# A change to a kernel

A Trainium2 kernel in raw Bass. Each change is traced through the code before it is run; then its result is given, and at the end why.

## The inputs

From the reference program:

~~~python
D_MODEL = 1024
BATCH = 1
SEQ = 512
DEPTH = 2
DEC_BATCH = 8
DEC_SEQ = 1
PAST_LEN = 1024
PAGE_SIZE = 128
N_EVEN = (DEPTH + 1) // 2
N_ODD = DEPTH // 2
D_CONV = D_MODEL // 2
CONV_W = 3
N_HEADS_B = 8
HEAD_DIM_B = (D_MODEL // 2) // N_HEADS_B
D_ATT = N_HEADS_B * HEAD_DIM_B
DILATED_PAIRS = ((128, 1), (512, 4), (2048, 16))
WINDOW_MAX = max(w for w, _ in DILATED_PAIRS)
ATT_BLOCK = 128
NEG_INF = -1e30
POOL_WINDOWS = (2, 4, 8, 16)
POOL_GROUP = D_MODEL // len(POOL_WINDOWS)
POOL_STATE = max(POOL_WINDOWS) - 1
PEER_HEADS = 8
PEER_QDIM = 256
PEER_HALF = PEER_QDIM // 2
N_KEYS = 128
N_EXPERTS = N_KEYS * N_KEYS
PEER_TOPK = 16
PEER_CHUNK = 256
NORM_EPS = 1e-6
kernel_name = 'hybrid_conv_dilated_pool_peer_step'
_drawn_inputs = setup_inputs
def setup_inputs(seed: int = 0) -> dict:
    key = jax.random.key(seed)
    ks = jax.random.split(key, 20)
    f32 = jnp.float32
    wb = min(WINDOW_MAX, PAST_LEN)
    def nrm(k, shape, scale):
        return jax.random.normal(k, shape, f32) * scale
    return {
        'x_prompt': nrm(ks[0], (BATCH, SEQ, D_MODEL), 1.0),
        'x_sample': nrm(ks[1], (DEC_BATCH, DEC_SEQ, D_MODEL), 1.0),
        'state_conv': nrm(ks[2], (N_EVEN, DEC_BATCH, CONV_W - 1, D_CONV), 1.0),
        'state_win_k': nrm(ks[3], (N_EVEN, DEC_BATCH, wb, N_HEADS_B, HEAD_DIM_B), 1.0),
        'state_win_v': nrm(ks[4], (N_EVEN, DEC_BATCH, wb, N_HEADS_B, HEAD_DIM_B), 1.0),
        'state_pool': nrm(ks[5], (N_ODD, DEC_BATCH, POOL_STATE, D_MODEL), 1.0),
        'norm_mix': 1.0 + nrm(ks[6], (DEPTH, D_MODEL), 0.1),
        'w_in_ab': nrm(ks[7], (N_EVEN, D_MODEL, 3 * D_CONV + 3 * D_ATT), D_MODEL ** -0.5),
        'conv_w': nrm(ks[8], (N_EVEN, CONV_W, D_CONV), 0.5),
        'w_out_ab': nrm(ks[9], (N_EVEN, D_CONV + D_ATT, D_MODEL), (D_CONV + D_ATT) ** -0.5),
        'pool_w': nrm(ks[10], (N_ODD, len(POOL_WINDOWS), POOL_GROUP, POOL_GROUP), POOL_GROUP ** -0.5),
        'pool_b': nrm(ks[11], (N_ODD, len(POOL_WINDOWS), POOL_GROUP), 0.01),
        'pool_scale': 1.0 + nrm(ks[12], (N_ODD, D_MODEL), 0.1),
        'norm_ffn': 1.0 + nrm(ks[13], (DEPTH, D_MODEL), 0.1),
        'peer_wq': nrm(ks[14], (DEPTH, D_MODEL, PEER_HEADS * PEER_QDIM), D_MODEL ** -0.5),
        'peer_subkeys': nrm(ks[15], (DEPTH, PEER_HEADS, 2, N_KEYS, PEER_HALF), PEER_HALF ** -0.5),
        'peer_u': nrm(ks[16], (DEPTH, N_EXPERTS, D_MODEL), D_MODEL ** -0.5),
        'peer_v': nrm(ks[17], (DEPTH, N_EXPERTS, D_MODEL), 0.2),
        'norm_final': 1.0 + nrm(ks[18], (D_MODEL,), 0.1),
    }
def setup_inputs(seed=0):
    import zlib
    import numpy as np
    out = dict(_drawn_inputs(seed))
    spreads = {}
    factors = {'pool_b': 6.141}
    for name, (base, spread) in spreads.items():
        noise = np.random.default_rng([zlib.crc32(name.encode()), seed]).standard_normal(out[name].shape)
        drawn = base * np.exp(spread * noise) if base else spread * noise
        out[name] = __import__('jax').numpy.asarray(drawn.astype(out[name].dtype))
    for name, factor in factors.items():
        out[name] = (out[name] * factor).astype(out[name].dtype)
    return out
~~~

## The kernel

This version passes the check below. Parts that the changes do not touch are left out, as marked.

~~~python
import concourse.bass as bass
from concourse import mybir
from concourse.alu_op_type import AluOpType as ALU
from contextlib import ExitStack
import math
f32 = mybir.dt.float32
u32 = mybir.dt.uint32
i32 = mybir.dt.int32
ACT = mybir.ActivationFunctionType
AX = mybir.AxisListType
P = 128
D = 1024
KD = D // P
SEQ = 512
T = SEQ // P
B = 8
L = 2
NH = 8
HD = 64
# ... lines 20 to 22 left out
PH = 8
HC = 2 * PH
NK = 128
NE = NK * NK
TOP = 16
# ... lines 28 to 32 left out
GW = D // NG
PS = max(POOL_W) - 1
WC = P
NW = 3
BT = T // 2
# ... lines 38 to 47 stand in the diff
LOW = PH * B
SAMPLE_ROWS = 65
LOC = (P, P, SAMPLE_ROWS)
TASKS = T * PH + 1
NORMS = ((1, 2, 0), (1, 2, 0), (3, 4), (3, 4), (1, 2), (1, 2), (3, 4, 0), (3, 4, 0), (1,), (2,), (3,), (4,), (0,))
FINAL = 8
def has_sample(l, b):
    return (l, b) in ((0, 0), (1, 1))
def pieces(l, b):
    out = []
    e = 4 * l + 2 * b
    def norm(e):
        out.extend([(("squares", e), 2), (("normed", e), 2)])
# ... lines 61 to 99 left out
        for half in range(2):
# ... lines 101 to 125 left out
        for half in range(2):
# ... lines 127 to 148 left out
    for hc in range(HC):
        if hc + 1 < HC:
            out.append((("q", l, b, hc + 1), 2.8))
        out.append((("sc", l, b, hc), 0.2))
# ... lines 153 to 155 left out
def opening():
    todo = pieces(0, 0)
    n = [piece for piece, _ in todo].index(("sc", 0, 0, EARLY - 1)) + 1
    return [piece for piece, _ in todo[:n]], todo[n:]
AHEAD = TOP // 2
HALF = TOP // 2
def searched_at(task):
    return (task - 1) * TOP - AHEAD
def agenda():
    found = {}
    def spread(todo, start, end):
        scale = (end - start) / sum(n for _, n in todo)
        at = float(start)
# ... lines 169 to 177 stand in the diff
        spread(todo[n:], queries, end)
    for at, todo in found.items():
# ... lines 180 to 194 stand in the diff
    return tau % TASKS == T * PH
def steps(tau):
    return PAIRS if is_sample(tau) else TOP
def first(tau):
    return tau * TOP - tau // TASKS * (TOP - PAIRS)
def places(tau, k):
    n = TOP // steps(tau)
    return range(k * n, (k + 1) * n)
def jobs_of(piece):
    kind = piece[0]
    if kind in ("hT", "p", "v", "kn", "wo", "wt", "skT", "pp", "pps", "pl", "q", "sc"):
        return [piece]
    if kind == "small":
        return [("conv_state",), ("conv_w",)]
# ... lines 209 to 224 left out
    if kind == "weights":
        return [("ssT",), ("spT",)]
    return []
def all_pieces():
    return [piece for l in range(L) for b in range(2) for piece, _ in pieces(l, b)]
def chunk_list():
    return [piece for piece in all_pieces() if piece[0] in ("p", "v", "wo", "q")]
def psum_jobs():
    names = [job for piece in all_pieces() for job in jobs_of(piece)]
    cut = names.index(("hT", 3, 0, 0))
    uses, jobs = [0] * NB, {}
    at = -1
    for i, name in enumerate(names):
        at = (at + 1) % (NB if i < cut else NB - 1)
        jobs[name] = (at, uses[at])
# ... lines 240 to 246 stand in the diff
    ctx = ExitStack()
    with ctx:
        def sb(name, shape, dt=f32):
            return ctx.enter_context(nc.sbuf_tensor(name, shape, dt))
        def sem(name):
            return ctx.enter_context(nc.semaphore(name))
        X = sb("X", [P, T + 1, D])
        H = sb("H", [P, (T + 1) * D])
# ... lines 255 to 268 stand in the diff
        POOL_CUR = sb("POOL_CUR", [P, NG, P])
        POOL_PREV = sb("POOL_PREV", [P, NG, P])
        POOL_FIRST = sb("POOL_FIRST", [P, NG, P])
        POOL_STATE_M = sb("POOL_STATE_M", [P, NG, B])
        POOL_NEW_M = sb("POOL_NEW_M", [P, NG, B])
        diag = sb("diag", [P, DIAGS, P])
        sel_b = sb("sel_b", [P, B])
        pidx = sb("pidx", [P, PAIRS], u32)
        pex = sb("pex", [P, PAIRS])
# ... lines 278 to 300 left out
        cs = sb("cs", [P, SETS, TOP])
        ncs = sb("ncs", [P, SETS])
        idx = sb("idx", [P, SETS, TOP], u32)
        ex = sb("ex", [P, SETS, TOP])
        exsum = sb("exsum", [P, SETS])
        rsum = sb("rsum", [P, 2])
# ... lines 307 to 314 stand in the diff
        masked = (RING[:, 3 * KV:3 * KV + DA], prod[:, 0:DA])
        o = 3 * KV + DA
        sk_nat0 = RING[:, o:o + HC * P].rearrange("p (h d) -> p h d", h=HC)
        o += HC * P
        q_s, k_s, v_s, unew = (RING[:, o + n * DA:o + (n + 1) * DA] for n in range(4))
        o += 4 * DA
        conv_rows = RING[0:3 * CA, o:o + P]
        conv_st_rows = RING[0:2 * B, o + P:o + P + DA]
        o += P + DA
        c_s, u_s, qT_s, kT_s = (RING[:, o + n * CA * B:o + (n + 1) * CA * B].rearrange("p (c b) -> p c b", c=CA)
                                for n in range(4))
        o += 4 * CA * B
        conv_st = RING[:, o:o + 2 * CA * B].rearrange("p (c b j) -> p c b j", c=CA, b=B)
        UW = BN + 2
# ... lines 329 to 334 left out
        S = H[:, 3 * D:4 * D].rearrange("p (a n) -> p a n", a=2)
# ... lines 336 to 343 left out
        poolw = KT[:, :, :].rearrange("p c n -> p (c n)").rearrange("p (g k n) -> p g k n", g=NG, k=2)
# ... lines 345 to 348 left out
        pstate = HTf[:, 0:D]
# ... lines 350 to 359 left out
        SP_ = SC[:, o:o + 2 * P + SAMPLE_ROWS]
        o += 2 * P + SAMPLE_ROWS
        SPT = SC[:, o:o + 3 * B * NH].rearrange("p (t n) -> p t n", t=3)
# ... lines 363 to 369 stand in the diff
        x2_loaded = sem("x2_loaded")
        g_loaded = sem("g_loaded")
        small_loaded = sem("small_loaded")
# ... lines 373 to 377 left out
        hrep_moved = sem("hrep_moved")
# ... lines 379 to 396 left out
        y_normed = sem("y_normed")
        k_scored = sem("k_scored")
        sy_done = sem("sy_done")
        sy_moved = sem("sy_moved")
# ... lines 401 to 416 stand in the diff
            return PSUM[:, JOBS[name][0], :]
        def wait_full(eng, name):
            b, use = JOBS[name]
            eng.wait_ge(bank_full[b], use + 1)
        def emptied(ins, name):
            ins.then_inc(bank_emptied[JOBS[name][0]], 1)
        def wait_emptied(eng, name):
            b, use = JOBS[name]
            eng.wait_ge(bank_emptied[b], use + 1)
        def task(l, i, h):
            return l * TASKS + i * PH + h
        def sample_task(l):
# ... lines 429 to 434 stand in the diff
            n = CHUNKS.index(piece)
            eng.wait_ge(w_loaded[n % NW], 16 * (n // NW + 1))
# ... lines 437 to 439 left out
        def _(sp):
# ... lines 441 to 444 left out
            def load_chunk(n):
# ... lines 446 to 448 left out
                elif piece[0] == "v":
                    src = w_in_ab[0, 5 * CA + piece[2]]
                elif piece[0] == "wo":
                    src = w_out_ab[0, piece[2]]
# ... lines 453 to 455 left out
            def load_norm(e):
# ... lines 457 to 459 left out
                sp.dma_start(G[:], src.to_broadcast([P, D])).then_inc(g_loaded, 16)
# ... lines 461 to 475 left out
            def front(piece):
# ... lines 477 to 509 left out
                if kind == "sc" and has_sample(*piece[1:3]) and piece[3] % 2 == 1:
                    h = piece[3] // 2
                    wait_emptied(sp, piece)
# ... lines 513 to 520 stand in the diff
                    sp.wait_ge(stored, stores[0])
                    sp.dma_start(sk_nat1, peer_subkeys[1]).then_inc(sk_loaded, 16)
                    sp.dma_start(poolw, pool_w[0]).then_inc(pool_loaded, 16)
                    sp.dma_start(pscale, pool_scale[0:1, :].to_broadcast([P, D])).then_inc(pool_loaded, 16)
                    sp.dma_start(pbias, pool_b.rearrange("o g n -> o (g n)").to_broadcast([P, D])).then_inc(pool_loaded, 16)
                if piece == ("squares", 6):
                    wait_full(sp, ("q", 1, 0, HC - 1))
                    sp.dma_start(pstate[0:B * PS, :], state_pool[0].rearrange("b j n -> (b j) n")).then_inc(state_loaded, 16)
# ... lines 529 to 534 stand in the diff
            sp.dma_start(X[0:B, 0, :], x_sample.rearrange("b s d -> (b s) d")).then_inc(x_loaded, 16)
            load_norm(0)
            for n in range(NW):
                load_chunk(n)
            sp.dma_start(conv_rows, conv_w[0].rearrange("i (c p) -> (i c) p", p=P)).then_inc(small_loaded, 16)
            sp.dma_start(conv_st_rows, state_conv[0].rearrange("b j n -> (b j) n")).then_inc(small_loaded, 16)
            sp.dma_start(sk_nat0, peer_subkeys[0]).then_inc(sk_loaded, 16)
# ... lines 542 to 548 left out
            for piece in all_pieces():
                front(piece)
            for t in range(T):
                sp.wait_ge(rows_normed, rows_by(FINAL + t))
                store(y_prompt[0, t * P:(t + 1) * P, :], Hv[:, t + 1, :])
            sp.wait_ge(rows_normed, rows_by(FINAL + T))
# ... lines 555 to 563 left out
        def _(pool):
            made = [0]
            def step(ins):
                made[0] += 1
                ins.then_inc(pool_consts, 1)
                pool.wait_ge(pool_consts, made[0])
# ... lines 570 to 593 left out
            for src, out in ((state_win_k, win_k_sample), (state_win_v, win_v_sample)):
                for b in range(B):
                    wait_full(pool, pace[n])
                    if n >= 2:
                        pool.wait_ge(cache_copied[n % 2], 16 * (n // 2))
                    pool.dma_start(out[0, b, 0:PAST - 1, :].rearrange("r n -> (r n)").rearrange("(a n) -> a n", a=P),
# ... lines 600 to 631 stand in the diff
            def open_bank(name):
                b, use = JOBS[name]
                assert use == sum(JOBS[other][0] == b for other in opened), name
                opened.append(name)
                if use:
                    pe.wait_ge(bank_emptied[b], use)
                return PSUM[:, b, :]
            def close_bank(ins, name):
                ins.then_inc(bank_full[JOBS[name][0]], 1)
            def transposes(name, width, pieces):
                out = open_bank(name)
                for n, src in enumerate(pieces):
                    rows, cols = src.shape
                    last = nc.tensor.transpose(out[0:cols, n * width:n * width + rows], src, ident[0:rows, 0:rows])
                close_bank(last, name)
            def chunks(row, n=4):
                return [row[:, c * P:(c + 1) * P] for c in range(n)]
# ... lines 649 to 677 left out
            def weighted(b, m):
# ... lines 679 to 681 left out
                if h == 0 and t >= 1:
                    pe.wait_ge(y_normed, t)
# ... lines 684 to 687 left out
                if h == NH - 1:
                    pe.wait_ge(y_normed, t + 1)
# ... lines 690 to 775 left out
            def front(piece):
# ... lines 777 to 840 left out
                if kind == "wt":
# ... lines 842 to 844 left out
                    at, n = (BN, B) if j == "s" else (j * P, P)
# ... lines 846 to 858 left out
                if kind == "pl":
                    pool_mapped(*piece[1:])
                if kind == "q":
                    l, b, hc = piece[1:]
                    if hc == 0:
# ... lines 864 to 867 left out
                if kind == "sc":
                    l, b, hc = piece[1:]
                    wait_emptied(pe, ("q", l, b, hc))
                    out = open_bank(piece)
                    for j in range(BT + has_sample(l, b)):
                        m = P if j < BT else B
# ... lines 874 to 917 stand in the diff
            def copy_out(name, out, src, scale=1.0):
                wait_full(act, name)
                emptied(nc.scalar.activation(out, src, ACT.Copy, scale=scale), name)
# ... lines 921 to 939 left out
            def front(piece):
# ... lines 941 to 952 left out
                if kind == "p" and piece[2] in "cqk":
                    b, k, c = piece[1:]
                    big, small, scale = {"c": (uT[:, c, 2:UW], c_s, 1.0), "q": (qT[:, c, :], qT_s, HD ** -0.5),
# ... lines 956 to 986 left out
                if kind == "weights":
# ... lines 988 to 995 left out
                if kind == "q":
                    l, b, hc = piece[1:]
                    if hc >= 2:
                        wait_full(act, ("sc", l, b, hc - 2))
                    w = HT_N if has_sample(l, b) else BN
                    copy_out(piece, qp[:, hc % 2, 0:w], bank(piece)[:, 0:w])
            def gates(par, tau):
# ... lines 1003 to 1039 stand in the diff
                    for place in places(tau, k):
                        between(tau, place)
            front(("squares", FINAL + T))
        @block.vector
        def _(dve):
            chain = {"n": 0}
            def step(ins):
                chain["n"] += 1
                ins.then_inc(dve_chain, 1)
                dve.wait_ge(dve_chain, chain["n"])
            V = nc.vector
            def squares(e):
                for s in NORMS[e]:
                    n = P if s else B
                    chain["n"] += 1
                    V.tensor_tensor_reduce(out=Hv[0:n, s, :], in0=X[0:n, s, :], in1=X[0:n, s, :], scale=1.0,
                                           scalar=0.0, op0=ALU.mult, op1=ALU.add,
                                           accum_out=ss[0:n, s:s + 1]).then_inc(dve_chain, 1)
                dve.wait_ge(dve_chain, chain["n"])
                V.tensor_scalar(ss[:], ss[:], 1.0 / D, EPS, ALU.mult, ALU.add).then_inc(squares_ready, 1)
            def normed_rows(e):
                dve.wait_ge(root_ready, e + 1)
                step(V.reciprocal(rstd[:], rstd[:]))
                dve.wait_ge(g_loaded, 16 * (min(e, FINAL) + 1))
                for s in NORMS[e]:
                    n = P if s else B
                    V.scalar_tensor_tensor(out=Hv[0:n, s, :], in0=X[0:n, s, :], scalar=rstd[0:n, s:s + 1],
                                           in1=G[0:n, :], op0=ALU.mult, op1=ALU.mult).then_inc(rows_normed, 1)
# ... lines 1068 to 1071 left out
            V.memset(RING[:, 0:2 * KV], 0.0).then_inc(kv_cleared, 1)
# ... lines 1073 to 1104 left out
            def sample_placed(l):
                for n in range(2):
                    dve.wait_ge(sample_moved[n], 16 * PH * (l + 1))
            def conv_consts():
# ... lines 1109 to 1111 left out
                wait_full(dve, ("conv_w",))
                emptied(V.tensor_copy(convw[:, :, :].rearrange("p i c -> p (i c)"), bank(("conv_w",))[:, 0:3 * CA]),
                        ("conv_w",))
                wait_emptied(dve, ("conv_state",))
                wait_emptied(dve, ("conv_w",))
# ... lines 1117 to 1153 left out
            def masked_scores(b, m):
# ... lines 1155 to 1163 left out
                V.tensor_scalar(negm[:, m % 2:m % 2 + 1], negm[:, m % 2:m % 2 + 1], -1.0, None, ALU.mult).then_inc(max_ready, 1)
            def counted(b, m):
# ... lines 1166 to 1169 left out
                V.tensor_tensor_reduce(out=S[:, m % 2, 0:n], in0=S[:, m % 2, 0:n],
                                       in1=COUNT[:, T - 1 - t:T, :].rearrange("p a b -> p (a b)"), scale=1.0, scalar=0.0,
                                       op0=ALU.mult, op1=ALU.add, accum_out=den[:, t % 2, h:h + 1]).then_inc(probs_ready, 1)
            def attention_normed(t):
# ... lines 1174 to 1177 left out
                V.tensor_tensor(Y[:, t % 2, :].rearrange("p (h d) -> p h d", h=NH),
                                PSUM[:, 5, :].rearrange("p (h d) -> p h d", h=NH),
                                rden[:, t % 2, :].unsqueeze(2).to_broadcast([P, NH, HD]), ALU.mult).then_inc(y_normed, 1)
# ... lines 1181 to 1185 left out
            def sample_scored(b):
# ... lines 1187 to 1193 left out
                V.tensor_reduce(S_all[:, :, b, :], prod.rearrange("p (t h d) -> p t h d", t=3, h=NH), AX.X,
                                ALU.add).then_inc(k_scored, 1)
            def sample_weights():
                R = B * NH
# ... lines 1198 to 1200 left out
                V.tensor_scalar(snegm[0:R, :], snegm[0:R, :], -1.0, None, ALU.mult).then_inc(smax_ready, 1)
# ... lines 1202 to 1206 left out
                V.tensor_scalar(SP_[0:R, 0:NS], SP_[0:R, 0:NS], srden[0:R, :], None, ALU.mult).then_inc(sprobs_ready, 1)
                wait_full(dve, ("spT",))
                for c in range(3):
                    ins = V.tensor_copy(SPT[0:LOC[c], c, :], bank(("spT",))[0:LOC[c], c * R:(c + 1) * R])
# ... lines 1211 to 1220 left out
            def sample_gathered():
                dve.wait_ge(sy_done, B)
                V.tensor_copy(YT[:, CA:2 * CA, BN:HT_N],
                              PSUM[:, 6, 0:CA * B].rearrange("p (c b) -> p c b", c=CA)).then_inc(sy_moved, 1)
            def projected(b, j, half):
                piece = ("wt", b, j, half)
                slot, n = (0, B) if j == "s" else (b * BT + j + 1, P)
                row = X[0:n, slot, half * 512:(half + 1) * 512]
# ... lines 1229 to 1233 left out
            def pool_added(b, j, half):
# ... lines 1235 to 1242 left out
                emptied(V.tensor_tensor(X[0:n, s, cols], out, X[0:n, s, cols], ALU.add), piece)
                wait_emptied(dve, piece)
            def key_scores(l, b, hc):
                piece = ("sc", l, b, hc)
                h = hc // 2
                wait_full(dve, piece)
                last = V.tensor_copy(SCt[:, b * BT:(b + 1) * BT, hc, :],
                                     bank(piece)[:, 0:BN].rearrange("p (t k) -> p t k", t=BT))
                if has_sample(l, b):
                    if h >= 2 or l:
                        dve.wait_ge(sample_moved[h % 2], 32 * (PH // 2 * l + h // 2))
                    last = V.tensor_copy(sc_s[0:B, h % 2, hc % 2, :], bank(piece)[0:B, BN:BN + NK])
                emptied(last, piece)
            def front(piece):
                kind = piece[0]
                if kind == "squares":
                    if piece[1] == 2:
                        dve.wait_ge(x2_loaded, 16 * BT)
                    if piece[1] == 3:
                        dve.wait_ge(tail_stored, 16)
                    if piece[1] == 7:
                        dve.wait_ge(pool_stored, 32)
                    squares(piece[1])
                if kind == "normed":
                    normed_rows(piece[1])
                    if piece[1] == 0:
                        pool_matrices()
                if kind == "small":
                    conv_consts()
                if kind == "p" and piece[2] == "x":
                    conv_input(piece[1], piece[3])
                if kind == "p" and piece[2] == "b":
                    convolved(piece[1], piece[3])
                if kind == "attend":
                    attend(*piece[1:])
                if kind == "count" and piece[2] < BT * NH:
                    counted(*piece[1:])
                if kind == "qrep":
                    sample_scored(piece[1])
                if kind == "weights":
                    sample_weights()
                if kind == "so":
                    sample_output(piece[1])
                if kind == "gathered":
                    sample_gathered()
                if kind == "wt":
                    projected(*piece[1:])
                if kind == "pl":
                    pool_added(*piece[1:])
                if piece == ("mixed", 0):
                    dve.wait_ge(rows_normed, rows_by(4))
                    V.tensor_copy(prev_rows, Hv[:, BT, :]).then_inc(prev_saved, 1)
                    dve.wait_ge(prev_saved, 1)
                if kind == "sc":
                    key_scores(*piece[1:])
            def search(part, src, st, offset, paired):
# ... lines 1299 to 1324 left out
                if part == 8:
                    V.tensor_scalar(ncs[:, st:st + 1], cs[:, st, 0:1], -1.0, None, ALU.mult).then_inc(cs_ready, 1)
                    step(V.max_index(ci[:, 8:16], cs[:, st, 8:16], candw))
                if part == 9:
# ... lines 1329 to 1331 left out
                if part == 10:
# ... lines 1333 to 1335 left out
                if part == 11:
                    step(V.tensor_tensor(onehot[:], onehot[:], sif[:].unsqueeze(2).to_broadcast([P, 2, TOP, TOP]), ALU.mult))
                if part == 12:
                    step(V.tensor_reduce(picked[:], onehot[:], AX.X, ALU.add))
                    step(V.tensor_scalar(picked[:, 0, :], picked[:, 0, :], float(NK), float(offset), ALU.mult, ALU.add))
                if part == 13 and paired:
                    V.tensor_tensor(pidx[0:LOW, :], pairs(picked[:, 0, :], True), pairs(picked[:, 1, :], True), ALU.add)
                    V.tensor_tensor(pidx[LOW:P, :], pairs(picked[:, 0, :], False), pairs(picked[:, 1, :], False),
                                    ALU.add).then_inc(idx_ready, 1)
# ... lines 1345 to 1377 stand in the diff
                n, part = divmod(at, TOP)
                l, place = divmod(n, TASKS)
                if n >= L * TASKS:
                    return
                if part == 0:
                    if place == T * PH:
                        sample_placed(l)
                    elif place % (BT * PH) < PH:
                        h = place % PH
                        wait_emptied(dve, ("sc", l, place // (BT * PH), 2 * h))
# ... lines 1388 to 1418 stand in the diff
                if piece == ("sc", 0, 0, 1):
# ... lines 1420 to 1455 stand in the diff
         ("pool_prompt", (1, 1, PS, D)), ("pool_sample", (1, B, PS, D))]
def kernel(**inputs):
    import numpy as _np
    import concourse.bacc as _bacc
    from concourse.bass_utils import run_bass_kernel_spmd as _run
# ... lines 1461 to 1467 stand in the diff
            a = _np.ascontiguousarray(a.reshape(len(a), KD, P, -1, WC).transpose(0, 3, 2, 1, 4))
        if name == "peer_subkeys":
            a = _np.ascontiguousarray(a.transpose(0, 3, 1, 2, 4)).reshape(L, NK, HC, NK)
        if name == "pool_w":
            a = _np.ascontiguousarray(a.reshape(1, NG, 2, P, GW).transpose(0, 3, 1, 2, 4))
        arrays[f"in_{name}"] = a
        args.append(nc.dram_tensor(f"in_{name}", a.shape, mybir.dt.from_np(a.dtype), kind="ExternalInput").ap())
    for name, shape in _OUTS:
# ... lines 1476 to 1484 left out
~~~

## The check

Each version is built for the chip and then run in the instruction-level simulator with its race detector on. The run must end, and the outputs must be finite and agree with the reference within bounds. A version can fail by a data race, a semaphore race, a deadlock, NaN or inf, wrong values, a read of memory that it has not written, or a refusal by the build. The simulator fills memory that was never written with NaN and refuses most reads of bytes that still belong to an earlier tile. The race detector takes semaphore waits and drains, with what follows from them, as order. Queue order serves between TensorE's matmuls and transposes, except in the row-tile case below; on another engine it does not order a compute instruction's write after an earlier compute instruction's read, whatever the distance. It also counts as data races, when nothing orders them, two engines on one PSUM bank and 32-partition quadrant, reads included; two matmuls from different row tiles of one tiling mode into one bank and quadrant; and two Pool instructions in which different Q7 cores both read or both write the same 16 partitions, the cores being counted from each operand's start partition. A wait on an engine's compute instruction covers its earlier compute instructions. Most reads of SBUF or PSUM bytes last written under another tensor's name are refused, padding included.

## Change 1, to the kernel above

~~~diff
--- before.py
+++ after.py
@@ -38,10 +38,12 @@
 BN = BT * P
 HT_N = BN + B
 NB = 5
-ACC_BANK = 6
-ROW_BANK = 4
-U_SLOTS = 5
-V_SLOTS = 8
+ACC_BANKS = (6, 4)
+SLOTS = 7
+ROW = 2 * D
+DVE_LAG = 3
+ADD_AT = 3
+LEAD = 6
 DIAGS = 4
 SETS = 4
 PAIRS = TOP // 2
@@ -169,9 +171,9 @@
         for piece, n in todo:
             found.setdefault(math.floor(at), []).append(piece)
             at += n * scale
-    spread(opening()[1], -TOP, 1.5 * TOP)
-    for l, b, start, queries, end in ((0, 1, 1.5 * TOP, 12 * TOP, 19 * TOP), (1, 0, 19 * TOP, 27 * TOP, TASKS * TOP),
-                                      (1, 1, TASKS * TOP, 43 * TOP, 50 * TOP)):
+    spread(opening()[1], -LEAD, 2.5 * TOP)
+    for l, b, start, queries, end in ((0, 1, 2.5 * TOP, 12.8 * TOP, 19.8 * TOP), (1, 0, 20 * TOP, 28 * TOP, 33.8 * TOP),
+                                      (1, 1, 34 * TOP, 44 * TOP, 51 * TOP)):
         todo = pieces(l, b)
         n = [piece for piece, _ in todo].index(("q", l, b, 0))
         spread(todo[:n], start, queries)
@@ -180,15 +182,15 @@
         for piece in todo:
             if piece[0] == "sc":
                 l, b, hc = piece[1:]
-                assert at + TOP + 1 < searched_at(l * TASKS + b * BT * PH + hc // 2), piece
+                assert at + DVE_LAG < searched_at(l * TASKS + b * BT * PH + hc // 2), piece
     return found
 AGENDA = agenda()
 def closing():
     found = {}
-    for t in range(T - 1):
-        found[TASKS + (t + 1) * PH, 6] = [("squares", FINAL + t)]
-        found[TASKS + (t + 1) * PH, 10] = [("normed", FINAL + t)]
-    found[L * TASKS - 1, 8] = [("squares", FINAL + T - 1)]
+    for t in range(T):
+        task = min(TASKS + (t + 1) * PH + 1, L * TASKS - 1)
+        found[task, 8] = [("squares", FINAL + t)]
+        found[task, 12] = [("normed", FINAL + t)]
     return found
 CLOSING = closing()
 def is_sample(tau):
@@ -240,7 +242,7 @@
         uses[at] += 1
     return jobs
 def build(nc, x_prompt, x_sample, state_conv, state_win_k, state_win_v, state_pool, norm_mix, w_in_ab,
-          conv_w, w_out_ab, pool_w, pool_b, pool_scale, norm_ffn, peer_wq, peer_subkeys, peer_u, peer_v,
+          conv_w, w_out_ab, pool_w, pool_b, pool_scale, norm_ffn, peer_wq, peer_subkeys, peer_uv,
           norm_final, y_prompt, y_sample, conv_prompt, conv_sample, win_k_prompt, win_k_sample,
           win_v_prompt, win_v_sample, pool_prompt, pool_sample):
     JOBS = psum_jobs()
@@ -255,14 +257,13 @@
         Hv = H[:, :].rearrange("p (s d) -> p s d", d=D)
         HT = sb("HT", [P, KD, HT_N])
         SC = sb("SC", [P, T * HC * NK + 2 * NK])
-        RING = sb("RING", [P, (U_SLOTS + V_SLOTS) * D])
+        RING = sb("RING", [P, SLOTS * ROW])
         WCH = sb("WCH", [P, NW, KD, WC])
         KT = sb("KT", [P, CA, SEQ])
         VN = sb("VN", [P, T, DA])
         YT = sb("YT", [P, KD, HT_N])
         SKT = sb("SKT", [P, HC, NK])
         G = sb("G", [P, D])
-        hrep = sb("hrep", [P, D])
         ident = sb("ident", [P, P])
         COUNT = sb("COUNT", [P, T, P])
         MASKED = sb("MASKED", [P, T, P])
@@ -307,8 +308,8 @@
         dots = sb("dots", [P, SETS, TOP])
         act_h = sb("act_h", [P, SETS, TOP])
         gate = sb("gate", [P, SETS, TOP])
-        u_rows = RING[:, 0:U_SLOTS * D].rearrange("p (s d) -> p s d", d=D)
-        v_rows = RING[:, U_SLOTS * D:].rearrange("p (s d) -> p s d", d=D)
+        rows = RING[:, :].rearrange("p (s n) -> p s n", n=ROW)
+        hrep = (H[:, BT * D + D:BT * D + 2 * D], KT[:, :, :].rearrange("p c n -> p (c n)")[:, 0:D])
         KV = 3 * DA
         kv = RING[:, 0:2 * KV].rearrange("p (a t n) -> p a t n", a=2, t=3)
         prod = RING[:, 2 * KV:3 * KV]
@@ -363,7 +364,6 @@
         assert o + 3 * B * NH <= T * HC * NK
         CHUNKS = chunk_list()
         PSUM = ctx.enter_context(nc.psum_tensor("PSUM", [P, 8, 512], f32))
-        row = PSUM[:, ROW_BANK:ROW_BANK + 2, :].rearrange("p a n -> p (a n)")
         bank_full = [sem(f"bank_full{b}") for b in range(NB)]
         bank_emptied = [sem(f"bank_emptied{b}") for b in range(NB)]
         x_loaded = sem("x_loaded")
@@ -401,16 +401,16 @@
         sprobs_ready = sem("sprobs_ready")
         smax_ready = sem("smax_ready")
         sexp_ready = sem("sexp_ready")
-        u_landed = [sem(f"u_landed{s}") for s in range(U_SLOTS)]
-        v_landed = [sem(f"v_landed{s}") for s in range(V_SLOTS)]
+        landed = [sem(f"landed{s}") for s in range(SLOTS)]
+        ring_cleared = sem("ring_cleared")
         prev_saved = sem("prev_saved")
-        u_freed = sem("u_freed")
+        dot_done = sem("dot_done")
         v_freed = sem("v_freed")
         idx_ready = sem("idx_ready")
         cs_ready = sem("cs_ready")
         gates_exp = sem("gates_exp")
-        gelu_done = sem("gelu_done")
-        gate_ready = sem("gate_ready")
+        act_chain = sem("act_chain")
+        weights_ready = sem("weights_ready")
         diag_ready = sem("diag_ready")
         acc_added = sem("acc_added")
         def bank(name):
@@ -429,6 +429,8 @@
             return l * TASKS + T * PH
         def unit(l, n):
             return l * (T + 1) + n
+        def accumulator(n):
+            return ACC_BANKS[0 if n < BT or n % 2 else 1]
         def rows_by(e, n=None):
             return sum(len(slots) for slots in NORMS[:e]) + (len(NORMS[e]) if n is None else n)
         def wait_chunk(eng, piece):
@@ -513,8 +515,12 @@
                     for at in (0, LOW):
                         sp.dma_start(sc64[at + h * B:at + (h + 1) * B, :], sc_s[0:B, h % 2, :, :].rearrange("p c k -> p (c k)")).then_inc(sample_moved[h % 2], 16)
                 if kind == "scored" and has_sample(*piece[1:3]):
-                    for h in range(2 * PH):
-                        sp.dma_start(hrep[h * B:(h + 1) * B, :], Hv[0:B, 0, :]).then_inc(hrep_moved, 16)
+                    if piece[1]:
+                        wait_full(sp, ("pl", 1, BT, 1))
+                        spread_sample(1)
+                if piece == ("q", 1, 0, 4):
+                    sp.wait_ge(dot_done, first(task(0, BT + 1, 0)))
+                    spread_sample(0)
                 if piece == ("squares", 4):
                     wait_emptied(sp, ("yT", 1, BT - 1))
                     wait_full(sp, ("q", 0, 1, HC - 1))
@@ -529,6 +535,9 @@
                 if piece == ("normed", 6):
                     sp.dma_start(pool_prompt[0, 0, :, :], Hv[P - PS:P, T, :]).then_inc(pool_stored, 16)
                     sp.dma_start(pool_sample[0, :, PS - 1, :], Hv[0:B, 0, :]).then_inc(pool_stored, 16)
+            def spread_sample(l):
+                for h in range(2 * PH):
+                    sp.dma_start(hrep[l][h * B:(h + 1) * B, :], Hv[0:B, 0, :]).then_inc(hrep_moved, 16)
             for t in range(BT):
                 sp.dma_start(X[:, t + 1, :], x_prompt[0, t * P:(t + 1) * P, :]).then_inc(x_loaded, 16)
             sp.wait_ge(consts, 1)
@@ -600,32 +609,20 @@
                                    src[0, b, 1:PAST, :].rearrange("r n -> (r n)").rearrange("(a n) -> a n", a=P)
                                    ).then_inc(cache_copied[n % 2], 16)
                     n += 1
-            def gather(rows, slots, table, landed, tau, k):
+            def gather(tau, k):
                 use = first(tau) + k
+                if use >= SLOTS:
+                    pool.wait_ge(v_freed, use - SLOTS + 1)
                 at = pidx[:, k:k + 1] if is_sample(tau) else idx[:, tau % SETS, k:k + 1]
                 pool.indirect_dma_start(
-                    rows[:, use % slots, :], None, table.rearrange("l e d -> (l e) d"),
+                    rows[:, use % SLOTS, :], None, peer_uv.rearrange("l e n -> (l e) n"),
                     bass.IndirectOffsetOnAxis(ap=at, axis=0),
-                ).then_inc(landed[use % slots], 16)
-            def gather_u(tau, k):
-                pool.wait_ge(u_freed, first(tau) + k + 1)
-                gather(u_rows, U_SLOTS, peer_u, u_landed, tau, k)
-            def gather_v(tau, k):
-                if k % 2 == 0:
-                    pool.wait_ge(v_freed, first(tau) + k + 2)
-                gather(v_rows, V_SLOTS, peer_v, v_landed, tau, k)
-            pool.wait_ge(idx_ready, 1)
-            for k in range(TOP):
-                gather_u(0, k)
+                ).then_inc(landed[use % SLOTS], 16)
+            pool.wait_ge(ring_cleared, 1)
             for tau in range(L * TASKS):
-                follows = tau + 1 < L * TASKS
-                if follows:
-                    pool.wait_ge(idx_ready, tau + 2)
-                for place in range(TOP):
-                    if follows and place in [places(tau + 1, k)[0] for k in range(steps(tau + 1))]:
-                        gather_u(tau + 1, place * steps(tau + 1) // TOP)
-                    if place in [places(tau, k)[-1] for k in range(steps(tau))]:
-                        gather_v(tau, place * steps(tau) // TOP)
+                pool.wait_ge(idx_ready, tau + 1)
+                for k in range(steps(tau)):
+                    gather(tau, k)
         @block.tensor
         def _(pe):
             opened = []
@@ -874,44 +871,44 @@
                         last = nc.tensor.matmul(out[0:m, j * P:(j + 1) * P], qp[:, hc % 2, j * P:j * P + m],
                                                 SKT[:, hc, :], start=True, stop=True)
                     close_bank(last, piece)
-            def accumulate(k, tau, n, out_n, opens, closes, bank0=ACC_BANK):
+            def accumulate(n, tau, k, out_n, opens, closes):
                 use = first(tau) + k
-                pe.wait_ge(v_landed[use % V_SLOTS], 16 * (use // V_SLOTS + 1))
                 pe.wait_ge(diag_ready, use + 1)
                 for half in range(2):
-                    last = nc.tensor.matmul(PSUM[0:out_n, bank0 + half, :], diag[0:n, k % DIAGS, 0:out_n],
-                                            v_rows[0:n, use % V_SLOTS, half * 512:(half + 1) * 512],
+                    last = nc.tensor.matmul(PSUM[0:out_n, accumulator(n) + half, :], diag[:, use % DIAGS, 0:out_n],
+                                            rows[:, use % SLOTS, D + half * 512:D + half * 512 + 512],
                                             start=opens and k == 0, stop=closes and k == steps(tau) - 1,
                                             skip_group_check=True)
                 last.then_inc(v_freed, 1)
-            def tile_unit(l, i):
-                if unit(l, i):
-                    pe.wait_ge(acc_added, unit(l, i))
-                for h in range(PH):
-                    for k in range(TOP):
-                        accumulate(k, task(l, i, h), P, P, h == 0, h == PH - 1)
-                        for piece in AGENDA.get(task(l, i, h) * TOP + k, ()):
-                            front(piece)
+            def wait_accumulator(n):
+                if n == BT:
+                    wait_emptied(pe, [name for name in JOBS if JOBS[name][0] == ACC_BANKS[1]][-1])
+                    pe.wait_ge(y_normed, T)
+                elif n:
+                    pe.wait_ge(acc_added, min(n, max(n - 1, 1)))
+            def front_at(tau, k):
+                for place in places(tau, k):
+                    for piece in AGENDA.get(tau * TOP + place, ()):
+                        front(piece)
             pe.wait_ge(consts, 2)
             for piece in opening()[0]:
                 front(piece)
-            pe.sem_inc(v_freed, V_SLOTS)
-            for n in range(-TOP, 0):
-                for piece in AGENDA.get(n, ()):
+            for at in range(-LEAD, 0):
+                for piece in AGENDA.get(at, ()):
                     front(piece)
             for l in range(L):
                 for i in range(T):
-                    tile_unit(l, i)
-                if l == 0:
-                    pe.wait_ge(acc_added, unit(l, T))
-                else:
-                    for name in opened[-NB:]:
-                        wait_emptied(pe, name)
+                    n = unit(l, i)
+                    wait_accumulator(n)
+                    for h in range(PH):
+                        for k in range(TOP):
+                            accumulate(n, task(l, i, h), k, P, h == 0, h == PH - 1)
+                            front_at(task(l, i, h), k)
+                n = unit(l, T)
+                wait_accumulator(n)
                 for k in range(PAIRS):
-                    accumulate(k, sample_task(l), P, B, True, True, 0 if l else ACC_BANK)
-                    for place in places(sample_task(l), k):
-                        for piece in AGENDA.get(sample_task(l) * TOP + place, ()):
-                            front(piece)
+                    accumulate(n, sample_task(l), k, B, True, True)
+                    front_at(sample_task(l), k)
             assert len(opened) == len(JOBS)
         @block.scalar
         def _(act):
@@ -1003,37 +1000,38 @@
                 act.wait_ge(cs_ready, tau + 1)
                 nc.scalar.activation(ex[:, par, :], cs[:, par, :], ACT.Exp, bias=ncs[:, par:par + 1],
                                      accum_out=exsum[:, par:par + 1]).then_inc(gates_exp, 1)
-            def activate(tau, half):
-                n = steps(tau) // 2
-                part = slice(half * n, (half + 1) * n)
-                act.wait_ge(u_freed, first(tau) + (half + 1) * n + U_SLOTS)
-                nc.scalar.activation(act_h[:, tau % SETS, part], dots[:, tau % SETS, part], ACT.Gelu).then_inc(gelu_done, 1)
+            chained = [0]
+            def chain(ins):
+                chained[0] += 1
+                ins.then_inc(act_chain, 1)
+                act.wait_ge(act_chain, chained[0])
             def diagonal(tau, k):
-                if 2 * k % steps(tau) == 0:
-                    act.wait_ge(gate_ready, 2 * tau + 2 * k // steps(tau) + 1)
+                use, st = first(tau) + k, tau % SETS
+                column = slice(k, k + 1)
                 selector, n = (sel_b[:], B) if is_sample(tau) else (ident[:], P)
-                act.wait_ge(v_freed, first(tau) + k + 1 + V_SLOTS - DIAGS)
-                nc.scalar.activation(diag[:, k % DIAGS, 0:n], selector, ACT.Copy,
-                                     scale=gate[:, tau % SETS, k:k + 1]).then_inc(diag_ready, 1)
+                weight = pex[:, column] if is_sample(tau) else ex[:, st, column]
+                if k == 0:
+                    act.wait_ge(weights_ready, tau + 1)
+                act.wait_ge(dot_done, use + 1)
+                chain(nc.scalar.activation(act_h[:, st, column], dots[:, st, column], ACT.Gelu))
+                chain(nc.scalar.activation(gate[:, st, column], act_h[:, st, column], ACT.Copy, scale=weight))
+                if use >= DIAGS:
+                    act.wait_ge(v_freed, use - DIAGS + 1)
+                nc.scalar.activation(diag[:, use % DIAGS, 0:n], selector, ACT.Copy,
+                                     scale=gate[:, st, column]).then_inc(diag_ready, 1)
             def between(tau, place):
-                if place == 1:
-                    activate(tau, 1)
-                    if tau + 1 < L * TASKS:
-                        gates((tau + 1) % SETS, tau + 1)
+                if place == 2 and tau + 1 < L * TASKS:
+                    gates((tau + 1) % SETS, tau + 1)
                 for piece in CLOSING.get((tau, place), ()):
                     front(piece)
-                if place == 9 and tau + 1 < L * TASKS:
-                    activate(tau + 1, 0)
-                if tau or place:
-                    for piece in AGENDA.get(tau * TOP + place - 1, ()):
-                        front(piece)
+                for piece in AGENDA.get(tau * TOP + place - 1, ()):
+                    front(piece)
             for piece in opening()[0]:
                 front(piece)
             gates(0, 0)
-            for n in range(-TOP, 0):
-                for piece in AGENDA.get(n, ()):
+            for at in range(-LEAD, -1):
+                for piece in AGENDA.get(at, ()):
                     front(piece)
-            activate(0, 0)
             for tau in range(L * TASKS):
                 for k in range(steps(tau)):
                     diagonal(tau, k)
@@ -1345,33 +1343,33 @@
                 elif part == 13:
                     V.tensor_tensor(idx[:, st, :], picked[:, 0, :], picked[:, 1, :], ALU.add).then_inc(idx_ready, 1)
             def product(tau, row, k):
-                round_, s = divmod(first(tau) + k, U_SLOTS)
-                dve.wait_ge(u_landed[s], 16 * (round_ + 1))
-                V.tensor_tensor_reduce(out=u_rows[:, s, :], in0=u_rows[:, s, :], in1=row, scale=1.0, scalar=0.0,
-                                       op0=ALU.mult, op1=ALU.add,
-                                       accum_out=dots[:, tau % SETS, k:k + 1]).then_inc(u_freed, 1)
+                use = first(tau) + k
+                u = rows[:, use % SLOTS, 0:D]
+                dve.wait_ge(landed[use % SLOTS], 16 * (use // SLOTS + 1))
+                V.tensor_tensor_reduce(out=u, in0=u, in1=row, scale=1.0, scalar=0.0, op0=ALU.mult, op1=ALU.add,
+                                       accum_out=dots[:, tau % SETS, k:k + 1]).then_inc(dot_done, 1)
             def pairs(ap, low):
                 return ap.rearrange("p (j two) -> p j two", two=2)[0:LOW, :, 0] if low else \
                     ap.rearrange("p (j two) -> p j two", two=2)[LOW:P, :, 1]
-            def weigh(tau, half):
-                st, n = tau % SETS, steps(tau) // 2
-                part = slice(half * n, (half + 1) * n)
-                if half == 0:
-                    dve.wait_ge(gates_exp, tau + 1)
-                    step(V.reciprocal(rsum[:, tau % 2:tau % 2 + 1], exsum[:, st:st + 1]))
-                    if is_sample(tau):
-                        V.tensor_copy(pex[0:LOW, :], pairs(ex[:, st, :], True))
-                        step(V.tensor_copy(pex[LOW:P, :], pairs(ex[:, st, :], False)))
-                weights = pex[:, part] if is_sample(tau) else ex[:, st, part]
-                dve.wait_ge(gelu_done, 2 * tau + half + 1)
-                V.scalar_tensor_tensor(out=gate[:, st, part], in0=weights, scalar=rsum[:, tau % 2:tau % 2 + 1],
-                                       in1=act_h[:, st, part], op0=ALU.mult, op1=ALU.mult).then_inc(gate_ready, 1)
+            def weigh(tau):
+                st = tau % SETS
+                total = rsum[:, tau % 2:tau % 2 + 1]
+                dve.wait_ge(gates_exp, tau + 1)
+                step(V.reciprocal(total, exsum[:, st:st + 1]))
+                if is_sample(tau):
+                    V.tensor_scalar(pex[0:LOW, :], pairs(ex[:, st, :], True), total[0:LOW, :], None, ALU.mult)
+                    last = V.tensor_scalar(pex[LOW:P, :], pairs(ex[:, st, :], False), total[LOW:P, :], None, ALU.mult)
+                else:
+                    last = V.tensor_scalar(ex[:, st, :], ex[:, st, :], total, None, ALU.mult)
+                last.then_inc(weights_ready, 1)
             Xf = X[:, :, :].rearrange("p s d -> p (s d)")
-            def add_unit(tau, at, n=P, bank0=ACC_BANK):
-                dve.wait_ge(v_freed, V_SLOTS + first(tau))
+            def add_unit(n):
+                l, i = divmod(n, T + 1)
+                tau, at, m = (sample_task(l), 0, B) if i == T else (task(l, i, PH - 1), (i + 1) * D, P)
+                dve.wait_ge(v_freed, first(tau) + steps(tau))
                 for half in range(2):
-                    rows = Xf[0:n, at + half * 512:at + half * 512 + 512]
-                    last = V.tensor_tensor(rows, PSUM[0:n, bank0 + half, :], rows, ALU.add)
+                    out = Xf[0:m, at + half * 512:at + half * 512 + 512]
+                    last = V.tensor_tensor(out, PSUM[0:m, accumulator(n) + half, :], out, ALU.add)
                 last.then_inc(acc_added, 1)
             NT = 2 * NK
             def search_step(at):
@@ -1388,31 +1386,16 @@
                         wait_emptied(dve, ("sc", l, place // (BT * PH), 2 * h + 1))
                 search(part, SC[:, place * NT:(place + 1) * NT], n % SETS, l * NE, place == T * PH)
             def between(tau, k):
-                if k == 2 and tau:
-                    weigh(tau - 1, 1)
-                if k == 10:
-                    weigh(tau, 0)
+                l, place = divmod(tau, TASKS)
+                if k == ADD_AT and tau and place % PH == 0:
+                    add_unit(unit(l, place // PH) - 1)
+                if k == 10 and tau + 1 < L * TASKS:
+                    weigh(tau + 1)
                 search_step((tau + 1) * TOP + k + AHEAD)
-                for piece in AGENDA.get((tau - 1) * TOP + k - 1, ()):
+                for piece in AGENDA.get(tau * TOP + k - DVE_LAG, ()):
                     front(piece)
-                for piece in CLOSING.get((tau - 1, k), ()):
+                for piece in CLOSING.get((tau, k), ()):
                     front(piece)
-            def tile_unit(l, i):
-                source = Hv[:, i + 1, :]
-                if l or i >= BT:
-                    wait_emptied(dve, [name for name in JOBS if JOBS[name][0] == ROW_BANK][-1])
-                    dve.wait_ge(u_freed, first(task(l, i, 0)) + U_SLOTS)
-                    step(V.tensor_copy(row, source))
-                    source = row
-                for h in range(PH):
-                    tau = task(l, i, h)
-                    for k in range(TOP):
-                        product(tau, source, k)
-                        between(tau, k)
-                    if h == 0 and i:
-                        add_unit(tau, i * D)
-                    elif h == 0 and l:
-                        add_unit(tau, 0, B)
             dve.wait_ge(x_loaded, 16 * (BT + 1))
             for piece in opening()[0]:
                 front(piece)
@@ -1420,36 +1403,35 @@
                     for j in range(4):
                         wait_emptied(dve, ("skT", 0, j))
                     dve.wait_ge(own_stored, 48)
-                    dve.sem_inc(u_freed, U_SLOTS)
+                    dve.sem_inc(ring_cleared, 1)
                 if piece[0:3] == ("sc", 0, 0) and piece[3] >= 1:
                     for at in range(6 * (piece[3] - 1), 6 * piece[3] if piece[3] + 1 < EARLY else TOP):
                         search_step(at)
             for at in range(TOP, TOP + AHEAD):
                 search_step(at)
+            weigh(0)
+            for at in range(-LEAD, -DVE_LAG):
+                for piece in AGENDA.get(at, ()):
+                    front(piece)
             for l in range(L):
                 for i in range(T):
-                    tile_unit(l, i)
+                    for h in range(PH):
+                        for k in range(TOP):
+                            product(task(l, i, h), Hv[:, i + 1, :], k)
+                            between(task(l, i, h), k)
                 tau = sample_task(l)
                 dve.wait_ge(hrep_moved, 32 * PH * (l + 1))
-                dve.wait_ge(u_freed, first(tau) + U_SLOTS)
-                step(V.tensor_copy(row, hrep[:]))
                 for k in range(PAIRS):
-                    product(tau, row, k)
+                    product(tau, hrep[l], k)
                     for place in places(tau, k):
                         between(tau, place)
-                if l == L - 1:
-                    weigh(tau, 1)
-                add_unit(sample_task(l), T * D)
-            dve.wait_ge(acc_added, unit(1, T))
-            squares(FINAL + T - 1)
-            normed_rows(FINAL + T - 1)
-            add_unit(L * TASKS, 0, B, 0)
+            add_unit(unit(1, T))
             dve.wait_ge(acc_added, unit(1, T + 1))
             squares(FINAL + T)
             normed_rows(FINAL + T)
 _INS = ["x_prompt", "x_sample", "state_conv", "state_win_k", "state_win_v", "state_pool", "norm_mix", "w_in_ab",
-        "conv_w", "w_out_ab", "pool_w", "pool_b", "pool_scale", "norm_ffn", "peer_wq", "peer_subkeys", "peer_u",
-        "peer_v", "norm_final"]
+        "conv_w", "w_out_ab", "pool_w", "pool_b", "pool_scale", "norm_ffn", "peer_wq", "peer_subkeys", "peer_uv",
+        "norm_final"]
 _OUTS = [("y_prompt", (1, SEQ, D)), ("y_sample", (B, 1, D)), ("conv_prompt", (1, 1, 2, DA)),
          ("conv_sample", (1, B, 2, DA)), ("win_k_prompt", (1, SEQ, DA)), ("win_k_sample", (1, B, PAST, DA)),
          ("win_v_prompt", (1, SEQ, DA)), ("win_v_sample", (1, B, PAST, DA)),
@@ -1461,7 +1443,10 @@
     nc = _bacc.Bacc("TRN2", target_bir_lowering=False, num_devices=1)
     arrays, args = {}, []
     for name in _INS:
-        a = _np.ascontiguousarray(inputs[name])
+        if name == "peer_uv":
+            a = _np.concatenate([inputs["peer_u"], inputs["peer_v"]], axis=-1)
+        else:
+            a = _np.ascontiguousarray(inputs[name])
         if name in ("state_win_k", "state_win_v"):
             a = a.reshape(1, B, PAST, DA)
         if name in ("w_in_ab", "w_out_ab", "peer_wq"):
~~~

### Trace

1. Hunks in order.
- Constants: `ACC_BANKS = (6, 4)`, `SLOTS = 7`, `ROW = 2048`, `DVE_LAG = 3`, `ADD_AT = 3`, `LEAD = 6`.
- `agenda`: spans -6..40, 40..204.8..316.8, 320..448..540.8, 544..704..816; new assert.
- `closing`: squares at (task, 8), normed at (task, 12).
- `peer_uv` replaces `peer_u`, `peer_v`; `RING` is 14 D wide.
- `hrep` becomes views of `H` (columns 3D..4D, slot 3) and `KT`; PSUM `row` goes.
- Semaphores: `landed[7]`, `ring_cleared`, `dot_done`, `act_chain`, `weights_ready`.
- `accumulator(n)` picks banks 6-7 or 4-5.
- SP: `spread_sample(l)`.
- Pool: one gather per use.
- PE: `accumulate`, `wait_accumulator`, `front_at`.
- ACT: per-column Gelu, gate, diag.
- DVE: `product` reads `Hv` directly; `weigh` scales `ex` in place; `add_unit(n)` at `ADD_AT`; agenda lag 3.
- Host concatenation.

2. Space. `RING` grows 4 KiB per partition and `hrep` gives 4 KiB back, so the total is unchanged.

3. Ring slots. TASKS = 33, `first(tau)` = 16 tau up to 32, `first(33)` = 520.
- Use 7 waits `v_freed >= 1`. PE's use 0 follows `diag_ready` 1, `dot_done` 1 and `landed[0] >= 16`, so the u read, the v read and the landing are chained.
- Use 520 takes slot 2, waits `v_freed >= 514`, and DVE waits `landed[2] >= 16*75`.
- `diag` slot `use % 4` waits `v_freed >= use - 3`.
- The first gather waits `ring_cleared`, raised after `own_stored` 48 as `u_freed` was. The v half used to be released by `pe.sem_inc(v_freed, V_SLOTS)` after the PE opening. The `RING` readers there sit in left-out lines.

4. Accumulators. Units 0, 1 use bank 6; 2, 4, 6, 8 bank 4; 3, 5, 7, 9 bank 6.
- Unit 1 waits `acc_added >= 1`. DVE adds unit 0 at task 8, k = 3, after `v_freed >= 128`.
- DVE needs `landed` for uses 128..131 first; use 131 needs `v_freed >= 125`, which PE gives without the add. No cycle.
- Unit 3 waits 2, unit 4 waits 3, unit 9 waits 8; each covers the previous tenant of the bank pair.
- Unit 2 waits the last bank-4 job and `y_normed >= T`; bank 5 is read by `attention_normed`. Jobs after `("hT", 3, 0, 0)` use only banks 0-3. Closed on the printed lines.
- `sample_gathered` reads bank 6. Where the sample pieces sit is left out.

5. Agenda against `add_unit`. Does norm 4 see finished rows?
- `("squares", 4)` at 320 runs on DVE at task 20, k = 3. It needs units 0 and 1, added at tasks 8 and 16.
- `("squares", 6)` at 544 runs at task 34, k = 3. It reads slots 3, 4, 0. Unit 3 is added at task 32, place 3; unit 4 at task 33, k = 3. Both are earlier.
- Each add is followed in the same `between` by `search_step`, whose `step` waits cover it where the part has one; part 11 is `step(V.tensor_tensor(onehot...))`. Closed.
- Final norms: tasks 42, 50, 58, 65 at place 8, after adds at tasks 41, 49, 57, 65 place 3. Normed 11 overwrites slot 4 at task 65, place 12, after the last product of task 64, with steps between.

6. `hrep[0]` is `Hv[:, 3, :]`. Who uses slot 3?
- Products of unit 2, tasks 16..23, read `Hv[:, 3, :]`.
- SP waits `dot_done >= first(task(0, 3, 0))` = 384, which is every product through task 23. Closed.
- SP reaches the line at `("q", 1, 0, 4)`, about position 448 + 20. DVE waits `hrep_moved >= 256` at use 512; no cycle, since the chunks SP loads before are consumed at earlier positions.
- The source `Hv[0:B, 0, :]` holds norm 1's slot 0. Norms 2..5 do not touch slot 0; norm 6 writes it at task 34, after DVE's `hrep_moved` wait. Closed.
- Norm 6's `squares` writes slot 3 after the task-32 products, with steps between.
- `S` also aliases slot 3, used by attention before norm 3 is written.

7. `hrep[1]` is `KT[:, 0:D]`, under `poolw`.
- `wait_full(sp, ("pl", 1, BT, 1))` names the last pool job if the sample index is `BT`; `wt` uses `"s"`. A wrong key would raise at build. The `pl` piece names are left out.
- The source must be norm 7's slot 0. The wait for `rows_normed`, in `load_norm`, is left out.

8. `ex`, `exsum`, `cs` sets.
- ACT `gates(tau+1)` at place 2 of tau writes `ex[(tau+1)%4]`, after `cs_ready >= tau+2`. That signal follows DVE's `weigh(tau-3)` by many steps. Closed.
- ACT's own read of `ex[st]` as scale at task tau-3 is covered by `chain`.
- DVE's `weigh(tau+1)` at k = 10 waits `gates_exp >= tau+2`. ACT place 2 needs `dot_done` of use 2 only. `cs_ready` for tau+1 comes at part 8, `(tau+1)*16 + k + 8` giving task tau+1 part 8 at k = 0 of tau. No cycle.
- DVE rewrites `cs[st]` in the search for tau+4, after `weigh(tau)` waited `gates_exp`. Closed.
- `pex` for task 65 is written after a `gates_exp` wait that follows ACT's task 32.

9. `dots`, `act_h`, `gate` reuse after four tasks.
- DVE's product at use u+64 waits `landed`, whose gather waited `v_freed >= u+58`, which follows ACT's Gelu on use u. Closed.
- `gate[:, st, k]` is read by the diag activation; later `act_chain` waits cover earlier ACT instructions.
- `idx[st]` for tau+4 is written at task tau+3, after `landed` waits that complete task tau's gathers. The gathers of task tau+1 wait `idx_ready >= tau+2`, given at k = 5 of tau.

10. Agenda ordering across engines. PE runs position p after use p, ACT after use p+1, DVE after use p+3.
- A PE piece at p that needs a DVE piece at p' ≤ p blocks until DVE reaches use p'+3. DVE needs `landed` for p+3, so `v_freed >= p-3`; PE has given p+1. Open.
- An ACT piece at p blocks after use p+1. DVE can run to use p+8. Open.
- Does an earlier-listed ACT or PE piece get waited on by ACT before PE runs it? ACT runs p after diag p+1; PE does use p then position p. Fine.
- PE at unit 1 stalls until DVE's task 8, k = 3. DVE's earlier pieces at 125..127 need PE at ≤127 and ACT at ≤127, which runs after diag 128, needing `v_freed >= 125`. `add_unit` precedes position 128 on DVE. Open.
- Unit 2 at use 256 waits attention pieces placed before 204.8.
- Lead-in: PE -6..-1, ACT -6..-2 then -1 at use 0, DVE -6..-4 then -3 at k = 0. All positions are covered once.

11. Shared semaphores. `hrep_moved` is waited only at full counts 256 and 512, with the second batch issued after SP's `("squares", 6)`-era waits. Whether that second batch is provably ordered after DVE's 256 wait: `pl` follows DVE's norm 6, which follows that wait. Closed. `landed[s]` reuse is ordered through `v_freed`.

12. PSUM banks against the queries. Search of task 33 (layer 1, block 0) part 0 runs at position 520; the assert needs the `sc` for head 0 before 517. The spread 448..540.8 puts `sc` 1 near 460, head 7 near 540 against 632. For block (0, 1): search at 248, `sc` 1 near 220. `SC` rows for tasks 0..7 are overwritten after 320, long after their search. Layer-1 block 1 writes `SCt` tiles 2-3 from 704, after tasks 16..31 were searched. The asserts hold.

13. Weighing. No printed line shows a fault. The riskiest new accesses are the banks 4-5 accumulator, closed by `wait_accumulator`'s `y_normed` and `wait_emptied`, and the `hrep[0]` overwrite of slot 3, closed by `sp.wait_ge(dot_done, 384)`. Open points are in left-out lines: `RING` readers before `ring_cleared`, `pl` names, `KT` readers. The forecast is a pass, with a data race the next likeliest.

Verdict before the run: it passes the check (chance of passing: 57 in 100).

### Result

The version failed with a data race.

~~~text
RaceCondition: Single-core race (core 0)
READ(X) without proper synchronization with prior op WRITE(X) which is DVE instruction #4494, but this READ is only synchronized with DVE instructions through #4489.
Prior Instruction I-25659 : DVE TensorTensor wait:S[v_freed]>=1032 out=[dt.float32@X_set+4096:[[5120, 128], [1, 512]]] in=[dt.float32@PSUM_set+2048:[[4096, 128], [1, 512]], dt.float32@X_set+4096:[[5120, 128], [1, 512]]] op=AluOpType.add 
Current Instruction I-25667 : DVE TENSOR_TENSOR_REDUCE out=[dt.float32@H_set+4096:[[5120, 128], [1, 1024]], dt.float32@ss_set+4:[[5, 128], [1, 1]]] in=[dt.float32@X_set+4096:[[5120, 128], [1, 1024]], dt.float32@X_set+4096:[[5120, 128], [1, 1024]], 0, 1] isa_opcode=174 verify=True op_name=TENSOR_TENSOR_REDUCE rd1_en=True subdim=0 shape=CustomDveShape.TTSS imm2=0.0 row=1 perf_max=0 stateful=False 
~~~

## Trying a fix

The message names two DVE instructions. The `TensorTensor` waiting `v_freed>=1032` is `add_unit(8)`: `first(64) + 16` is 1032, and element 4096 of `X` opens slot 4. The `TENSOR_TENSOR_REDUCE` reading that slot is `squares(11)`, at place 8 of task 65. The add runs at place 3. Step 5 relied on `search_step`, but at task 65 its `at` is at least 1064, so `n` is 66 and it returns without any `step`. No agenda piece remains, and the waits on `landed` cover gathers, not the add. Moving this add and norm into task 65 by `ADD_AT` and `closing` set it off. A repair must make DVE wait for the add's completion; `add_unit` itself raises `acc_added` to `n + 1`, so waiting there serves every unit.

~~~diff
--- before.py
+++ after.py
@@ -1372,4 +1372,5 @@
                     last = V.tensor_tensor(out, PSUM[0:m, accumulator(n) + half, :], out, ALU.add)
                 last.then_inc(acc_added, 1)
+                dve.wait_ge(acc_added, n + 1)
             NT = 2 * NK
             def search_step(at):
~~~

Units are added in order 0 to 9, so the count `n + 1` is exactly this add's own increment, and the wait covers both halves before `squares(11)` reads slot 4. The wait depends only on instructions DVE has already issued, so it adds no cycle, and it also orders the next increment. The wait before the last norm becomes redundant. What remains is a fault in the short tail after this point, or wrong values; a pass is likely. Chance of passing: 88 in 100.

The patched version passed the check.

The run confirms that the wait orders the add before `squares(11)`; the patched version was not run on a chip. The patch cures the fault with a real wait and keeps the change. Nine of its ten waits are spare: units 0 to 7 meet part 11's `step` directly afterwards, and unit 9 had its own wait. One detail above is off: at place 8 of task 65 `at` is 1072, so `n` is 67, not 66; `search_step` returns early all the same. A wait before `squares(11)` alone would also do.

## Why change 1 failed

By the check's rule, a DVE read of a DVE write needs a semaphore wait or a drain. Before the change, `dve.wait_ge(acc_added, unit(1, T))` stood before `squares(FINAL + T - 1)`; the change removed it. The Trainium skill, "VectorE: DVE Perf Modes", measured that one intervening DVE op removes such a stale read. Three products intervene here, so likely only the checker objects (not run on a chip).

The trace in hindsight. Step 5 closed the fault: "Each add is followed in the same `between` by `search_step`, whose `step` waits cover it where the part has one". It then listed task 65 without running that trip. Step 1 never listed the removed `dve.wait_ge(acc_added, unit(1, T))`. Step 13's "No printed line shows a fault" is false: the early return and the removed wait are both printed.

"After the last product of task 64, with steps between" holds for normed 11, which runs `step(V.reciprocal(rstd[:], rstd[:]))` before its write. It misses that `squares(11)` writes `Hv` slot 4 first, at place 8, with no step since that product. That write is ordered by `add_unit`'s `v_freed >= 1032` wait, which follows `dot_done` 1032 through ACT and PE.

Step 12's search positions are 16 too high. `searched_at` gives 504 for task 33, 616 for task 40 and 232 for task 16; the asserts still hold. Step 9's distance of 64 uses is 56 where task 32 is among the four tasks; the gather then waits `v_freed >= u+50`, which still follows the Gelu on use u.

To carry over. When a change drops an explicit wait between a write and a later access of the same bytes and relies on waits inside an interleaved helper, run the last trip, where the helper may return early. List each removed `wait_ge` and find what now orders the accesses that it ordered, where they still need order.
